# A change to a kernel

A Trainium2 kernel in raw Bass. Each change is traced through the code before it is run; then its result is given, and at the end why.

## The inputs

From the reference program:

~~~python
D_MODEL = 1024
BATCH = 1
SEQ = 1024
DEPTH = 2
GRID_W = 64
CTX_LEN = 256
N_MIXERS = 3
HEAD_DIM = 64
ROT_FREQS = HEAD_DIM // 4
ROPE_THETA = 10000.0
Q_BLOCK = 128
DIFF_HEADS = D_MODEL // (2 * HEAD_DIM)
DIFF_V_DIM = 2 * HEAD_DIM
SWA_Q_HEADS = D_MODEL // HEAD_DIM
SWA_KV_HEADS = 4
SWA_GROUP = SWA_Q_HEADS // SWA_KV_HEADS
WINDOW = 128
FOURIER_GROUPS = 4
FOURIER_GROUP_DIM = D_MODEL // FOURIER_GROUPS
N_GROUPS = 4
EXPERTS_PER_GROUP = 8
N_EXPERTS = N_GROUPS * EXPERTS_PER_GROUP
TOP_K = 2
D_EXPERT = 512
MOE_BLOCK = 128
EPS = 1e-6
NEG_INF = -1e30
kernel_name = 'hybrid_diffusion_trunk_diffattn_swa_fnet_hmoe'
_drawn_inputs = setup_inputs
def setup_inputs(seed: int = 0) -> dict:
    key = jax.random.key(seed)
    ks = iter(jax.random.split(key, 40))
    def nrm(shape, scale):
        return scale * jax.random.normal(next(ks), shape, jnp.float32)
    d = D_MODEL
    n_a = len(range(0, DEPTH, N_MIXERS))
    n_b = len(range(1, DEPTH, N_MIXERS))
    n_f = len(range(2, DEPTH, N_MIXERS))
    return {
        'x': nrm((BATCH, SEQ, d), 1.0),
        'c': nrm((BATCH, d), 1.0),
        'ctx': nrm((BATCH, CTX_LEN, d), 1.0),
        'c_ctx': nrm((d,), 1.0),
        'ada_w': nrm((DEPTH, d, 6 * d), 0.5 * d ** -0.5),
        'ada_b': nrm((DEPTH, 6 * d), 0.02),
        'norm1_g': 1.0 + nrm((DEPTH, d), 0.05),
        'norm2_g': 1.0 + nrm((DEPTH, d), 0.05),
        'a_wqkv': nrm((n_a, d, 3 * DIFF_HEADS * 2 * HEAD_DIM), d ** -0.5),
        'a_wo': nrm((n_a, DIFF_HEADS * DIFF_V_DIM, d), (DIFF_HEADS * DIFF_V_DIM) ** -0.5),
        'a_q_norm': 1.0 + nrm((n_a, HEAD_DIM), 0.05),
        'a_k_norm': 1.0 + nrm((n_a, HEAD_DIM), 0.05),
        'a_lambda_q1': nrm((n_a, HEAD_DIM), 0.1),
        'a_lambda_k1': nrm((n_a, HEAD_DIM), 0.1),
        'a_lambda_q2': nrm((n_a, HEAD_DIM), 0.1),
        'a_lambda_k2': nrm((n_a, HEAD_DIM), 0.1),
        'a_subln_g': 1.0 + nrm((n_a, DIFF_V_DIM), 0.05),
        'b_wqkv': nrm((n_b, d, (SWA_Q_HEADS + 2 * SWA_KV_HEADS) * HEAD_DIM), d ** -0.5),
        'b_wo': nrm((n_b, SWA_Q_HEADS * HEAD_DIM, d), (SWA_Q_HEADS * HEAD_DIM) ** -0.5),
        'b_q_norm': 1.0 + nrm((n_b, HEAD_DIM), 0.05),
        'b_k_norm': 1.0 + nrm((n_b, HEAD_DIM), 0.05),
        'b_sink': nrm((n_b, SWA_Q_HEADS), 0.5),
        'f_wo': nrm((n_f, d, d), d ** -0.5),
        'r_w1': nrm((DEPTH, d, N_GROUPS), d ** -0.5),
        'r_b1': nrm((DEPTH, N_GROUPS), 0.01),
        'r_w2': nrm((DEPTH, N_GROUPS, d, EXPERTS_PER_GROUP), d ** -0.5),
        'r_b2': nrm((DEPTH, N_GROUPS, EXPERTS_PER_GROUP), 0.01),
        'e_w13': nrm((DEPTH, N_EXPERTS, d, 2 * D_EXPERT), d ** -0.5),
        'e_w2': nrm((DEPTH, N_EXPERTS, D_EXPERT, d), D_EXPERT ** -0.5),
    }
def setup_inputs(seed=0):
    import zlib
    import numpy as np
    out = dict(_drawn_inputs(seed))
    spreads = {}
    factors = {'norm1_g': 4.963,
     'a_q_norm': 8.0,
     'a_k_norm': 8.0,
     'a_lambda_q1': 4.972,
     'a_lambda_q2': 8.0,
     'a_lambda_k2': 4.891,
     'a_subln_g': 3.336,
     'b_q_norm': 8.0,
     'b_k_norm': 8.0,
     'b_sink': 8.0,
     'r_b1': 8.0,
     'r_b2': 8.0}
    for name, (base, spread) in spreads.items():
        noise = np.random.default_rng([zlib.crc32(name.encode()), seed]).standard_normal(out[name].shape)
        drawn = base * np.exp(spread * noise) if base else spread * noise
        out[name] = __import__('jax').numpy.asarray(drawn.astype(out[name].dtype))
    for name, factor in factors.items():
        out[name] = (out[name] * factor).astype(out[name].dtype)
    return out
~~~

## The kernel

This version passes the check below. Parts that the changes do not touch are left out, as marked.

~~~python
import math
import concourse.bass as bass
from concourse import mybir
F32 = mybir.dt.float32
BF16 = mybir.dt.bfloat16
F32R = mybir.dt.float32r
I32 = mybir.dt.int32
ALU = mybir.AluOpType
ACT = mybir.ActivationFunctionType
AX = mybir.AxisListType.X
P = 128
D = 1024
KD = D // P
SEQ, CTX = 1024, 256
TX, TC = SEQ // P, CTX // P
# ... lines 16 to 18 left out
HD = 64
# ... lines 20 to 23 left out
NE = NG * EPG
# ... lines 25 to 29 left out
FIXED = [[16], [0, 1, 2]]
# ... lines 31 to 44 left out
def row_plan(l):
    order, own = row_order(l)
    units, first, at = [], [0] * NE, 0
    for r in order:
        first[r] = GRAIN * at
# ... lines 50 to 56 left out
    first[own] = P * len(units)
    return units, first, own
UNITS, FIRST, OWN = zip(*(row_plan(l) for l in range(2)))
assert all([r for r, at, size in UNITS[l][0]] == list(range(NE - len(FIXED[l]), NE)) for l in range(2))
NU = [len(units) for units in UNITS]
NBT = max(NU) + 1 + NFB + 1
EMPTY = 1 << 20
TILES = [TA, TX]
# ... lines 65 to 70 left out
def build(nc, x, c, ctx, c_ctx, ada_w, ada_b, norm1_g, norm2_g, a_wqkv, a_wo, a_q_norm, a_k_norm,
# ... lines 72 to 119 left out
        def __init__(self, tag, at=None):
# ... lines 121 to 127 left out
    psum = nc.alloc_psum_tensor("psum", [P, 8, HALF], F32)
# ... lines 129 to 139 left out
    class Chain:
        def __init__(self, name):
            self.sem, self.base, self.n = sem(name), 0, 0
        def link(self, eng, ins):
            self.n += 1
            ins.then_inc(self.sem, 1)
            eng.wait_ge(self.sem, self.base + self.n)
# ... lines 147 to 156 left out
    dvec, poolc = Chain("s_dve_chain"), Chain("s_pool_chain")
# ... lines 158 to 198 left out
    A = Arena("qkv", Q.at)
# ... lines 200 to 210 left out
    A = Arena("ada", after_qkv)
# ... lines 212 to 216 left out
    A = Arena("prep1", after_qkv)
    vstg = A("vstg", [P, TA, 256])
    A = Arena("tail", arena0_at + 178304)
# ... lines 220 to 223 left out
    A = Arena("prep")
# ... lines 225 to 283 left out
    def load_x(sp, l, t):
# ... lines 285 to 289 left out
        else:
            src = ctx[0, (t - TX) * P:(t - TX + 1) * P, :] if t >= TX else x[0, t * P:(t + 1) * P, :]
            if t >= 2:
                sp.wait_ge(s_pxn, t - 1)
            sp.dma_start(pxt0[:, t % 2], src).then_inc(s_px[t % 2], 16)
# ... lines 295 to 297 left out
    def sp_ahead(sp, l):
        sp.wait_ge(s_fbtab, l + 1)
        if l == 0:
            for t in range(2):
                load_x(sp, 1, t)
            for s in range(2):
                sp.dma_start(pg2[:, s], mod_d[0, s:s + 1, 5 * D:].broadcast_to([P, D])).then_inc(s_pg, 16)
# ... lines 305 to 346 left out
        for par in range(2):
# ... lines 348 to 369 left out
    def pe_front(pe, l):
# ... lines 371 to 419 left out
        for u in units:
            s = u.n
            first = s == 0
# ... lines 423 to 473 left out
    def act_small_loads(act, step):
        if step == 0:
            act.dma_start(sinks[:, :], b_sink.broadcast_to([P, 16])).then_inc(s_small, 16)
            act.dma_start(subg[:, :], a_subln_g.rearrange("o e -> e o")).then_inc(s_small, 16)
            for l in range(2):
                act.dma_start(brt[:, l, 0:NG], r_b1[l:l + 1, :].broadcast_to([P, NG])).then_inc(s_small, 16)
                act.dma_start(brt[:, l, NG:], r_b2[l:l + 1].rearrange("o g e -> o (g e)").broadcast_to([P, NE])).then_inc(s_small, 16)
# ... lines 481 to 487 left out
    def act_first_loads(act):
# ... lines 489 to 491 left out
        for dst, src in vecs:
            act.dma_start(dst, src.broadcast_to([P, HD])).then_inc(s_adabias, 16)
        act.wait_ge(s_adazero, 1)
        for l in range(2):
            for j in range(4):
                act.dma_start(adab[32 * j:32 * j + 2, 3 * l:3 * l + 3], ada_b[l:l + 1, :].rearrange("o (p j n) -> j o p n", p=3, j=4)[j].broadcast_to([2, 3, HALF])).then_inc(s_adabias, 16)
# ... lines 498 to 501 left out
    def act_front(act, l):
        units = UNIT[l]
        def weigh(t):
# ... lines 505 to 509 left out
            nc.scalar.activation(pu[:, t % 2], py2[:, t % 2, 0], ACT.Copy, scale=wsel[:, 0, tile:tile + 1]).then_inc(s_py0, 1)
# ... lines 511 to 527 left out
        def evac(u):
# ... lines 529 to 533 left out
            nc.scalar.activation(qstg[:, u.par, 0, 0:nb], psum[:, 2 + u.par, 0:nb * P].rearrange("p (b n) -> p b n", b=nb), ACT.Copy).then_inc(s_qhi, 1)
# ... lines 535 to 541 left out
        def take(u):
            act.wait_ge(s_qacc, u.U + 1)
            if u.kind == "v":
                at = (u.chunk - 4) * HALF
                nc.scalar.activation(V[:, u.t, at:at + HALF], psum[:, u.par, :], ACT.Copy).then_inc(s_qaccfree, 1)
# ... lines 547 to 602 left out
    def act_value_pairs(act):
        for g, (a, b) in enumerate(PAIRS):
# ... lines 605 to 607 left out
            nc.scalar.activation(vp[:, 0], psum[:, 7 * g % 4, :], ACT.Copy).then_inc(s_vc, 1)
    def pool_rstd(pool, dst, src, half, ready, request):
        settled(pool, *request)
        poolc.link(pool, nc.gpsimd.tensor_scalar(src, src, EPS, None, ALU.add))
        nc.gpsimd.tensor_tensor(dst, src, half, ALU.pow).then_inc(ready, 1)
    def pool_front(pool, l):
# ... lines 614 to 616 left out
        def rotate(u):
# ... lines 618 to 622 left out
            src = qxn[:, par, 0:heads * HD].rearrange("p (h a b f) -> p h a b f", a=2, b=2, f=16)
# ... lines 624 to 683 left out
    def dve_front(dve, l):
# ... lines 685 to 710 left out
        def low(u):
            if u.heads:
                m = u.heads // 2 * P
                dve.wait_ge(s_qhi, u.R + 1)
                nc.vector.tensor_tensor(qstg[:, u.par, 1].rearrange("p b n -> p (b n)")[:, 0:m], psum[:, 2 + u.par, 0:m],
                                        qstg[:, u.par, 0].bitcast(F32).rearrange("p b n -> p (b n)")[:, 0:m], ALU.subtract).then_inc(s_qev, 1)
        def rotate(u):
# ... lines 718 to 722 left out
            nc.vector.tensor_tensor(xn3, psum[:, par, 0:n].rearrange("p (h d) -> p h d", d=HD),
                                    qrs[:, par, 0:heads].unsqueeze(2).broadcast_to([P, heads, HD]), ALU.mult).then_inc(s_qxn, 1)
# ... lines 725 to 781 left out
    def dve_value_pairs(dve):
        V_ = nc.vector
# ... lines 784 to 803 left out
        V_.tensor_tensor(B12, B12, B11, ALU.subtract).then_inc(s_vd, 1)
        sums(1)
        for g, (a, b) in enumerate(PAIRS):
# ... lines 807 to 815 left out
            V_.tensor_tensor(A12, A12, vS[:, g % 2, 1], ALU.subtract).then_inc(s_vd, 1)
# ... lines 817 to 833 left out
    def load_router_columns(sp, l):
        for s in range(2 - l):
            for n, src in enumerate([mod_d[l, s, 4 * D:5 * D], mod_d[l, s, 3 * D:4 * D], norm2_g[l]]):
                sp.dma_start(rcol[:, s, n], src.rearrange("(k p) -> p k", p=P), allow_slow_non_contiguous=True).then_inc(s_rcol, 16)
# ... lines 838 to 843 left out
    A = Arena("out", after_V)
    oT = A("oT", [P, KD, NTOK])
    oT1 = nc.alloc_sbuf_tensor_at("out_oT1", [P, KD, SEQ], F32, offset=A.at - 4 * KD * SEQ)
    A = Arena("att0", A.at)
    KQ_AT = A.at
# ... lines 849 to 852 left out
        A.at = KQ_AT + (n + 1) * 8 * D * 4
# ... lines 854 to 871 left out
    A = Arena("att1")
# ... lines 873 to 875 left out
    A = Arena("att1b", KQ_AT)
# ... lines 877 to 891 left out
    def load_head(sp, h, only=None):
# ... lines 893 to 909 left out
    def load_q(sp, t, half):
        src = qk_d[4 * half:4 * half + 4, :, :, t * P:(t + 1) * P]
        for rows in range(2):
            for m in range(2):
                sp.dma_start(aq1[64 * rows:64 * rows + 64, half, m].bitcast(F32).rearrange("d u x n -> d (u x) n"),
                             src[:, :, 64 * m:64 * m + 64, :].rearrange("u x d n -> d (u x) n")).then_inc(s_aq[half], 16)
# ... lines 916 to 920 left out
        for par in range(2):
# ... lines 922 to 1016 left out
    def act_att0(act):
# ... lines 1018 to 1038 left out
        for n, (h, t) in enumerate(UNITS0):
# ... lines 1040 to 1044 left out
            nc.scalar.activation(aT0[:, n % 2, 0:4, :], psum[:, 6, 0:4 * P].rearrange("p (b n) -> p b n", n=P), ACT.Copy).then_inc(s_took[0], 1)
# ... lines 1046 to 1102 left out
    def pe_att1(pe):
        NU = len(UNITS1)
# ... lines 1105 to 1159 left out
    def act_att1(act):
        NU = len(UNITS1)
# ... lines 1162 to 1176 left out
        for n, (t, j) in enumerate(UNITS1):
            act.wait_ge(s_turn[0], N0 + n + 1)
            nc.scalar.activation(aT1[:, n % 2, 0:4, :], psum[:, 6, :].rearrange("p (b n) -> p b n", n=P), ACT.Copy).then_inc(s_took[0], 1)
# ... lines 1180 to 1182 left out
            if total > 8:
                nc.scalar.activation(aT1[:, n % 2, 8:total, :], psum[:, 6, 0:(total - 8) * P].rearrange("p (b n) -> p b n", n=P), ACT.Copy).then_inc(s_took[2], 1)
# ... lines 1185 to 1187 left out
    def dve_att1(dve):
        NU = len(UNITS1)
        def peak(n, m):
            if n >= NU:
# ... lines 1192 to 1195 left out
            dvec.link(dve, nc.vector.reduce_max(mx[:, n % 2, m:m + 1], psum[:, 3 * m:3 * m + 3, :].rearrange("p b n -> p (b n)")[:, 0:width], AX, negate=True))
            nc.vector.tensor_tensor(nmax[:, n % 2, m:m + 1], mx[:, n % 2, m:m + 1], negsink[:, h:h + 1], ALU.min).then_inc(s_nmax, 1)
        def weigh(n):
            if n >= NU:
# ... lines 1200 to 1202 left out
            dvec.link(dve, nc.vector.tensor_tensor(rden[:, q], den[:, q], es[:, q], ALU.add))
# ... lines 1204 to 1232 left out
    s_pinfree, s_y, s_x1, s_x1ss, s_x1rs, s_h, s_h2 = [sem(n) for n in ("s_pinfree", "s_y", "s_x1", "s_x1ss", "s_x1rs", "s_h", "s_h2")]
    s_h2t, s_h2ta, s_h2td, s_rl, s_rld = [sem(n) for n in ("s_h2t", "s_h2ta", "s_h2td", "s_rl", "s_rld")]
    s_x1st = [sem("s_x1st0"), sem("s_x1st1")]
    s_h2st = [sem("s_h2st0"), sem("s_h2st1")]
# ... lines 1237 to 1243 stand in the diff
    x1 = A("x1", [P, 2, D])
    xsq = A("sq", [P, 2, D])
    hm = A("hm", [P, 2, D])
    h2 = A("h2", [P, 2, D])
    xt1 = nc.alloc_sbuf_tensor_at("post_xt1", [P, 2, D], F32, offset=KQ_AT + 2 * D * 4)
    assert A.at <= KQ_AT + 8 * D * 4
    R = Arena("route", arena0_at + 178304)
    chosen = R("chosen", [P, 2, TA, NE])
    both = R("both", [P, TA, NE])
# ... lines 1253 to 1257 left out
    parts_ = R("parts", [P, 3, TA])
# ... lines 1259 to 1266 left out
    A = Arena("postc", KQ_AT + 16 * D * 4)
    h2T = A("h2T", [P, 2, KD, P])
    xss = A("ss", [P, 2])
    xrs = A("rs", [P, 2])
    bc1 = A("bc1", [P, 1, 4, D])
    wrs = A("wrs", [P, 2, KD, NG + NE])
# ... lines 1273 to 1279 stand in the diff
    fixany = R("fixany", [P, 2, NE])
    headrow = R("headrow", [P, 2, 3])
    headval = R("headval", [P, 2, TA, 2], BF16)
    def sp_post(sp, l):
        def step(t, par):
            T = TA * l + t
            if l:
                src = xs_d[ds(t * P, P), :]
            else:
                src = ctx[0, (t - TX) * P:(t - TX + 1) * P, :] if isinstance(t, int) and t >= TX else x[0, ds(t * P, P), :]
            sp.wait_ge(s_pinfree, T + 1)
            sp.dma_start(XT[l][:, par], src).then_inc(s_pin[par], 16)
# ... lines 1292 to 1304 stand in the diff
        def turn(T, par):
            pe.wait_ge(s_x1, T + 3)
            pe.wait_ge(s_h2ta, T + 1)
            pe.wait_ge(s_h2td, T + 1)
            for k in range(KD):
                ins = nc.tensor.transpose(psum[:, 4 + k // 4, (k % 4) * P:(k % 4 + 1) * P], x1[:, par, k * P:(k + 1) * P], ident)
# ... lines 1311 to 1351 left out
    def dve_pick(dve, l, t):
        V_ = nc.vector
        L = lambda ins: dvec.link(dve, ins)
# ... lines 1355 to 1369 left out
        V_.tensor_tensor(edist[:, t:t + 1], tops[:, 2:3], tops[:, 1:2], ALU.subtract)
# ... lines 1371 to 1373 left out
    def dve_fixed(dve, l):
        far, first, count = 1e6, float(FIXED[l][0]), float(len(FIXED[l]))
        for number, place in ((iota[:, 0:NE], fixrow[:, :]), (col(0), fixcol[:, :])):
            w = place.shape[1]
            nc.vector.tensor_scalar(fixany[:, 0, 0:w], number, first, None, ALU.is_ge)
            dvec.link(dve, nc.vector.tensor_scalar(fixany[:, 1, 0:w], number, first + count, None, ALU.is_lt))
            dvec.link(dve, nc.vector.tensor_tensor(fixany[:, 0, 0:w], fixany[:, 0, 0:w], fixany[:, 1, 0:w], ALU.mult))
            dvec.link(dve, nc.vector.tensor_scalar(fixany[:, 1, 0:w], number, far, far, ALU.mult, ALU.add))
            dvec.link(dve, nc.vector.tensor_tensor(fixany[:, 0, 0:w], fixany[:, 0, 0:w], fixany[:, 1, 0:w], ALU.mult))
            dvec.link(dve, nc.vector.tensor_tensor(place, fixany[:, 0, 0:w], number, ALU.add))
        for n, r in enumerate(range(NE - len(FIXED[l]), NE)):
            nc.vector.memset(headrow[:, 0, n:n + 1], float(GRAIN * ROOM[l][r]))
            nc.vector.memset(headrow[:, 1, n:n + 1], float(FIRST[l][r] + 1))
        for q in range(2):
            nc.vector.tensor_copy(headval[:, q, :, 0], col(1 + q).broadcast_to([P, TA]))
            ins = nc.vector.tensor_copy(headval[:, q, :, 1], cst[:, C_TOK:C_TOK + TA])
        dvec.link(dve, ins)
    def dve_post(dve, l):
        for n in range(2):
            nc.vector.tensor_copy(rowmap[:, n], col(3 + 2 * l + n).broadcast_to([P, P]))
        nc.vector.tensor_copy(expmap[:, :], col(0).broadcast_to([P, P]))
        dvec.link(dve, nc.vector.memset(pre[:, 0], 0.0))
# ... lines 1396 to 1400 left out
        def router_weights(s):
            col_of = lambda n: rcol[:, s, n].unsqueeze(2).broadcast_to([P, KD, NG + NE])
            dve.wait_ge(s_rcol, 96 + 48 * l)
            dvec.link(dve, nc.vector.scalar_tensor_tensor(rcol[:, s, 0], rcol[:, s, 0], 1.0, rcol[:, s, 2], ALU.add, ALU.mult))
            nc.vector.tensor_tensor(wrs[:, s], wrt[:, l], col_of(0), ALU.mult)
            dvec.link(dve, nc.vector.tensor_tensor(wsh[:, s], wrt[:, l], col_of(1), ALU.mult))
# ... lines 1407 to 1410 left out
        def upper(T, par):
            dve.wait_ge(s_h2t, T + 1)
# ... lines 1413 to 1423 stand in the diff
            nc.vector.scalar_tensor_tensor(logits[:, t, :], psum[:, 6 + par, 0:NG + NE], xrs[:, par:par + 1], rbias[:, s], ALU.mult, ALU.add).then_inc(s_rld, 1)
            dve.wait_ge(s_rld, T + 3)
        def step(t, par):
            T = TA * l + t
            s = int(t >= TX)
# ... lines 1429 to 1440 stand in the diff
            upper(T, par)
            if begin:
                dve.wait_ge(s_bcd, 1 + s + 2 * l)
            last = t == TILES[l] - 1
# ... lines 1445 to 1448 left out
            if last:
                ins.then_inc(s_rtp, 1)
            else:
                dvec.link(dve, ins)
# ... lines 1453 to 1457 left out
    def act_post(act, l):
        if l == 0:
            for s in s_x1st + s_h2st:
                act.sem_inc(s, 16)
            act.sem_inc(s_h2ta, 1)
        def lower(t, par):
            T = TA * l + t
            act.wait_ge(s_h2t, T + 1)
            nc.scalar.activation(h2T[:, par, 0:4, :], psum[:, 4, :].rearrange("p (b n) -> p b n", b=4), ACT.Copy).then_inc(s_h2ta, 1)
            act.wait_ge(s_h2, T + 1)
            act.dma_start(h2_d[ds(t * P, P), :], h2[:, par]).then_inc(s_h2st[par], 16)
        def step(t, par):
            T = TA * l + t
            act.wait_ge(s_x1, T + 3)
            if l:
                act.wait_ge(s_h2, T - 1)
            nc.scalar.activation((hm if l else xsq)[:, par], x1[:, par], ACT.Square, scale=1 / 32, accum_out=xss[:, par:par + 1]).then_inc(s_x1ss, 1)
            act.dma_start(xs_d[ds(t * P, P), :], x1[:, par]).then_inc(s_x1st[par], 16)
            lower(t, par)
        tile_steps(act, TILES[l], step)
    def pool_post(pool, l):
        def step(t, par):
            T = TA * l + t
            pool_rstd(pool, xrs[:, par:par + 1], xss[:, par:par + 1], neghalf[:, 0:1], s_x1rs, (s_x1ss, T + 1))
        tile_steps(pool, TILES[l], step, poolc, 1)
# ... lines 1483 to 1489 stand in the diff
    xg = M("xg", [P, 2, D])
    xT = M("xT", [P, KD, P])
# ... lines 1492 to 1503 left out
    A = Arena("route1", M_X + 4 * D)
# ... lines 1505 to 1524 left out
    fbn = R("fbn", [P, 2, NE])
# ... lines 1526 to 1530 left out
    def dve_route(dve, l):
        nt, fb0 = TILES[l], NU[l]
        V_ = nc.vector
        L = lambda ins: dvec.link(dve, ins)
        small = slice(0, NE)
        tp, tm = 10 * l, 8 * l
        f0, nf = FIXED[l][0], len(FIXED[l])
        dve.wait_ge(s_rtm, tm + 1)
        headrank = psum[:, 6, 0:nt * nf].rearrange("p (t f) -> p t f", f=nf)
        row = lambda n: headrow[:, n, 0:nf].unsqueeze(1).broadcast_to([P, nt, nf])
# ... lines 1541 to 1551 left out
        for q in range(2):
            V_.tensor_tensor(onlane[:, q, 0:nt], iota.unsqueeze(1).broadcast_to([P, nt, P]),
                             headlane[:, q, 0:nt].unsqueeze(2).broadcast_to([P, nt, P]), ALU.is_equal).then_inc(s_rtp, 1)
        dve.wait_ge(s_rtm, tm + 2)
        V_.scalar_tensor_tensor(key[:, :], psum[:, 1, 0:NE], float(NE), fixrow[:, :], ALU.mult, ALU.subtract)
        L(V_.scalar_tensor_tensor(keycol[small], psum[small, 3, 0:1], float(NE), fixcol[small], ALU.mult, ALU.subtract))
# ... lines 1558 to 1562 left out
        V_.tensor_scalar(headtab[:, 1:2], psum[:, 2, 1:2], 0.0, float(EMPTY), ALU.is_equal, ALU.mult)
        L(V_.tensor_scalar(headtab[:, 0:1], psum[:, 2, 1:2], 256.0, -256.0, ALU.mult, ALU.add))
        L(V_.tensor_tensor(headtab[:, 0:1], psum[:, 2, 0:1], headtab[:, 0:1], ALU.add))
        L(V_.tensor_tensor(headtab[:, 0:1], headtab[:, 0:1], headtab[:, 1:2], ALU.add))
        L(V_.tensor_copy(rowtab[:, 0:1], headtab[:, 0:1]))
        V_.tensor_scalar(toktab[:, 0:1], rowtab[:, 0:1], 1, None, ALU.arith_shift_right).then_inc(s_rtp, 1)
        dve.wait_ge(s_rtm, tm + 4)
        V_.tensor_scalar(byrank[small], psum[small, 4, 0:NE], col(0)[small], None, ALU.is_equal).then_inc(s_rtp, 1)
        dve.wait_ge(s_rtm, tm + 5)
        L(V_.tensor_copy(exptab[:, 0:NE], psum[:, 5, 0:NE]))
        dve.sem_inc(s_exptab, 1)
        dve.wait_ge(s_rtm, tm + 6)
        every = lambda row: row.unsqueeze(1).broadcast_to([P, nt, NE])
        rank = psum[:, 7, 0:nt * NE].rearrange("p (t e) -> p t e", e=NE)
        p3 = placed[:, 0:nt]
        b3 = beyond[:, 0:nt]
        L(V_.tensor_copy(fbn[:, 1], psum[:, 6, NE:2 * NE]))
        V_.tensor_copy(ends[:, :], psum[:, 6, 0:NE])
        L(V_.tensor_tensor(fbn[:, 0], psum[:, 1, 0:NE], fbn[:, 1], ALU.subtract))
        L(V_.tensor_scalar(fbn[:, 0], fbn[:, 0], 0.0, float(P - 1), ALU.max, ALU.add))
        L(V_.tensor_copy(fbi[:, 0], fbn[:, 0]))
        L(V_.tensor_scalar(fbi[:, 1], fbi[:, 0], 7, None, ALU.arith_shift_right))
        L(V_.tensor_copy(fbn[:, 0], fbi[:, 1]))
        L(V_.tensor_tensor_scan(cum[:, :], ones[:, 0:NE], fbn[:, 0], 0.0, ALU.mult, ALU.add))
        V_.tensor_scalar(blkcount[:, l:l + 1], cum[:, NE - 1:NE], 1.0, None, ALU.add)
# ... lines 1588 to 1594 stand in the diff
        L(V_.tensor_tensor(p3, rank, b3, ALU.add))
        for q in range(2):
            ins = V_.tensor_tensor(mine[:, q, 0:nt], chosen[:, q, 0:nt], p3, ALU.mult)
# ... lines 1598 to 1605 left out
        for q in range(2):
            ins = V_.tensor_tensor(onblk[:, q, 0:nt], iota[:, 0:NBT].unsqueeze(1).broadcast_to([P, nt, NBT]),
                                   blkf[:, q, 0:nt].unsqueeze(2).broadcast_to([P, nt, NBT]), ALU.is_equal)
            ins.then_inc(s_rt, 1)
        dve.wait_ge(s_rt, 2 * (l + 1))
        for q in range(2):
            V_.tensor_tensor(value[:, q, 0:nt, 1], onblk[:, q, 0:nt], cst[:, C_TOK:C_TOK + nt].unsqueeze(2).broadcast_to([P, nt, NBT]), ALU.mult)
            V_.tensor_tensor(onlane[:, q, 0:nt], iota.unsqueeze(1).broadcast_to([P, nt, P]),
                             lane[:, q, 0:nt].unsqueeze(2).broadcast_to([P, nt, P]), ALU.is_equal).then_inc(s_rtp, 1)
# ... lines 1615 to 1617 left out
        V_.tensor_scalar(table[:, 1, rest], tile, 0.0, float(EMPTY), ALU.is_equal, ALU.mult)
        L(V_.tensor_scalar(table[:, 0, rest], tile, 256.0, -256.0, ALU.mult, ALU.add))
        L(V_.tensor_tensor(table[:, 0, rest], code, table[:, 0, rest], ALU.add))
# ... lines 1621 to 1629 stand in the diff
        L = lambda ins: dvec.link(dve, ins)
        u = lambda n: parts_[:, n, 0:nt]
        dve.wait_ge(s_rta, 2 * l + 1)
# ... lines 1633 to 1638 left out
    def dve_fallback_table(dve, l):
        V_ = nc.vector
        L = lambda ins: dvec.link(dve, ins)
        L(V_.tensor_tensor(cmp_[:, :, :], cum[:, :].unsqueeze(1).broadcast_to([P, NFB, NE]),
                           iota[:, 0:NFB].unsqueeze(2).broadcast_to([P, NFB, NE]), ALU.is_le))
# ... lines 1644 to 1647 left out
    def act_route(act, l):
# ... lines 1649 to 1652 left out
        act_take_x(act, UBASE[l] + l)
        act.wait_ge(s_rt, 2 * (l + 1))
        for q in range(2):
            ins = nc.scalar.activation(value[:, q, 0:nt, 0], onblk[:, q, 0:nt], ACT.Copy, scale=col(1 + q))
        ins.then_inc(s_rta, 1)
# ... lines 1658 to 1663 stand in the diff
        if l == 0:
            pool.dma_start(xg[0:16, 0, 0:P], consts[0:16, 0:P]).then_inc(s_ys[0], 16)
            pool.wait_ge(s_ys[0], 16)
    def pe_route(pe, l):
        nt, tp = TILES[l], 10 * l
        f0, nf = FIXED[l][0], len(FIXED[l])
# ... lines 1670 to 1692 left out
        nc.tensor.matmul(rank, rowmap[small, 0], byrank[small].unsqueeze(1).broadcast_to([NE, nt, NE]), start=False, stop=True).then_inc(s_rtm, 1)
# ... lines 1694 to 1703 left out
    s_xg = [sem("s_xg0"), sem("s_xg1")]
    s_ys = [sem("s_ys0"), sem("s_ys1")]
    s_xt, s_xta, s_xtd, s_gate, s_sil, s_hh, s_ht, s_hte, s_y0, s_ya, s_yd, s_xz = [
# ... lines 1707 to 1727 stand in the diff
                        if (r, piece) not in chunk[l]:
                            chunk[l][r, piece] = count
                            new.append((count, r, piece))
                            count += 1
                        done[chunk[l][r, piece]] = (l, n, what)
                    steps[1] += 1
                    ready[l, n, what] = steps[1]
                plan.append((l, i, new))
        return plan, chunk, ready, {n: ready[at] for n, at in done.items()}, count
# ... lines 1737 to 1747 stand in the diff
        w2v = e_w2[l].rearrange("e (p k) f -> p e k f", p=P)
        experts = {}
        for pl, i, new in PLAN:
            for n, r, piece in new:
                if pl != l or not first <= n - CHUNKS[0] * l < last:
                    continue
                if r not in experts:
                    experts[r] = sp.value_load(exptab[0:1, r:r + 1], min_val=0, max_val=NE - 1)
                if n >= RING:
                    sp.wait_ge(s_used, FREED[n - RING])
                e = experts[r]
                src = w2v[:, ds(e, 1), :, :] if piece == 2 else w13v[:, ds(e, 1), 4 * piece:4 * piece + 4, :]
# ... lines 1760 to 1781 stand in the diff
        def gather(i):
            if i > nu:
                return
            if i >= 2:
                pool.wait_ge(s_xt, 2 * (xbase + i - 1))
            pool.indirect_dma_start(xg[:, i % 2], None, h2_d, bass.IndirectOffsetOnAxis(toktab[:, i:i + 1], 0),
                                    bounds_check=NTOK - 1, oob_is_err=False).then_inc(s_xg[i % 2], 16)
# ... lines 1789 to 1793 left out
        for s in s_h2st:
            pool.wait_ge(s, post_stored(l))
# ... lines 1796 to 1800 left out
        for i in range(nu):
# ... lines 1802 to 1804 left out
        scatter(nu - 1)
        pool_fallback(pool, l)
        for par in range(2):
            pool.wait_ge(s_ys[par], 16 + 16 * ys_count(l, par) if par == 0 else 16 * ys_count(l, par))
    def ys_count(l, par):
        return sum((NU[n] + 1 - par) // 2 for n in range(l + 1))
    def xg_count(l, i):
        return 16 * ((NU[0] + 2 - i % 2) // 2 * l + i // 2 + 1)
    def pe_moe(pe, l):
        nu, base, xbase = NU[l], UBASE[l], UBASE[l] + l
        def turn_x(i):
            pe.wait_ge(s_xg[i % 2], xg_count(l, i))
            cols = xg[:, i % 2].rearrange("p (c k) -> p k c", k=KD)
            for half in range(2):
                for k in range(4 * half, 4 * half + 4):
                    ins = nc.tensor.transpose(psum[:, 2 + half, (k % 4) * P:(k % 4 + 1) * P], cols[:, k], ident)
                ins.then_inc(s_xt, 1)
# ... lines 1822 to 1826 left out
        def arrived(i, piece):
            for r, at, size in UNITS[l][i]:
                n = CHUNK[l][r, piece]
                pe.wait_ge(s_ring[slot_of(n)], 16 * loads_of(n))
        def gate_up(i, between=None):
            pe.wait_ge(s_xta, xbase + i + 1)
            pe.wait_ge(s_xtd, xbase + i + 1)
            for half in range(2):
                arrived(i, half)
                for k in range(4):
                    for bank in range(2):
                        for r, part in columns(i):
                            ins = nc.tensor.matmul(psum[part, bank, :], xT[:, 4 * half + k, part], ring[:, slot_of(CHUNK[l][r, half]), k, bank * DE:(bank + 1) * DE],
# ... lines 1840 to 1845 left out
        def down(i):
            pe.wait_ge(s_hte, base + i + 1)
            if base + i:
                pe.wait_ge(s_ya, base + i)
                pe.wait_ge(s_yd, base + i)
            arrived(i, 2)
            for h in range(2):
                for k in range(4):
                    for r, part in columns(i):
                        ins = nc.tensor.matmul(psum[part, 5 + h, :], hT2[:, k, part], ring[:, slot_of(CHUNK[l][r, 2]), k, h * HALF:(h + 1) * HALF],
                                               start=(k == 0), stop=(k == 3))
                ins.then_inc(s_used if h else s_y0, 1)
        def turn_h(i):
            pe.wait_ge(s_hh, base + i + 1)
            cols = hh[:, :].rearrange("p (c k) -> p k c", k=4)
            for k in range(4):
                ins = nc.tensor.transpose(psum[:, 4, k * P:(k + 1) * P], cols[:, k], ident)
            ins.then_inc(s_ht, 1)
        pe_idle(12, 3)
        turn_x(0)
# ... lines 1866 to 1874 stand in the diff
    def used_by(l, i, what):
        return READY[l, i, what]
    def act_moe(act, l):
        nu, base, xbase = NU[l], UBASE[l], UBASE[l] + l
        def take_x(i):
            act.wait_ge(s_xt, 2 * (xbase + i) + 1)
            nc.scalar.activation(xT[:, 0:4, :], psum[:, 2, :].rearrange("p (b n) -> p b n", b=4), ACT.Copy).then_inc(s_xta, 1)
# ... lines 1882 to 1886 left out
        def take_y(i):
            act.wait_ge(s_used, used_by(l, i, "down"))
            if ys_need(l, i):
                act.wait_ge(s_ys[i % 2], ys_need(l, i))
            nc.scalar.activation(yo[:, i % 2, HALF:], psum[:, 6, :], ACT.Copy).then_inc(s_ya, 1)
        for i in range(nu + 1):
            if i < nu:
                silu(i)
                take_x(i + 1)
            if i and l == 0:
                take_y(i - 1)
        act_fallback(act, l)
    def ys_need(l, i):
        before = (NU[0] + 1 - i % 2) // 2 * l + i // 2
        return 16 * before + 16 * (i % 2 == 0) if before else 0
    def dve_moe(dve, l):
        nu, base, xbase = NU[l], UBASE[l], UBASE[l] + l
        def take_x(i):
            dve.wait_ge(s_xt, 2 * (xbase + i) + 2)
            nc.vector.tensor_copy(xT[:, 4:8, :], psum[:, 3, :].rearrange("p (b n) -> p b n", b=4)).then_inc(s_xtd, 1)
        def multiply(i):
            dve.wait_ge(s_sil, base + i + 1)
            dve.wait_ge(s_used, used_by(l, i, "up"))
            nc.vector.tensor_tensor(hh[:, :], psum[:, 1, :], sg[:, :], ALU.mult).then_inc(s_hh, 1)
        def take_h(i):
            dve.wait_ge(s_ht, base + i + 1)
            nc.vector.tensor_copy(hT2[:, :, :], psum[:, 4, :].rearrange("p (b n) -> p b n", b=4)).then_inc(s_hte, 1)
        def take_y(i):
            dve.wait_ge(s_y0, base + i + 1)
            if ys_need(l, i):
                dve.wait_ge(s_ys[i % 2], ys_need(l, i))
            if l == 0:
                nc.vector.tensor_copy(yo[:, i % 2, 0:HALF], psum[:, 5, :]).then_inc(s_yd, 1)
            else:
                dve.wait_ge(s_fg, 16)
# ... lines 1922 to 1935 stand in the diff
    s_ow = [sem("s_ow0"), sem("s_ow1")]
    s_ox, s_ope, s_oea, s_oed, s_oys, s_oidx = [sem(n) for n in ("s_ox", "s_ope", "s_oea", "s_oed", "s_oys", "s_oidx")]
    s_ow2, s_fg = sem("s_ow2"), sem("s_fg")
    counts = {}
    def fallback_loop(eng, l, body):
        n = eng.value_load(blkcount[0:1, l:l + 1], min_val=1, max_val=NFB + 1)
        n = eng.snap(n, min_val=1, max_val=NFB + 1)
        before = counts.get((eng, 0), 0)
# ... lines 1944 to 1948 left out
    def sp_fallback(sp, l):
        w13v = e_w13[l].rearrange("e (p k) f -> p e k f", p=P)
# ... lines 1951 to 1965 left out
    def pool_fallback(pool, l):
        par = NU[l] % 2
        pool.wait_ge(s_xt, 2 * (UBASE[l] + NU[l] + l + 1))
        def body(b, B):
            nc.gpsimd.tensor_copy(gidx[:, :], toktab[:, ds(b + NU[l] + 1, 1)])
            nc.gpsimd.tensor_copy(sidx[:, :], rowtab[:, ds(b + NU[l], 1)]).then_inc(s_oidx, 1)
# ... lines 1972 to 1981 left out
    def pe_fallback(pe, l):
        nu, base = NU[l], UBASE[l]
        par = nu % 2
        pe.wait_ge(s_xta, base + nu + l + 1)
        pe.wait_ge(s_xtd, base + nu + l + 1)
        def body(b, B):
# ... lines 1988 to 2008 left out
            pe.wait_ge(s_ya, base + nu)
            pe.wait_ge(s_yd, base + nu)
# ... lines 2011 to 2015 left out
    def act_fallback(act, l):
        if l == 0:
            act.sem_inc(s_oea, 3)
        def body(b, B):
# ... lines 2020 to 2022 left out
            nc.scalar.activation(xT[:, 0:4, :], psum[:, 2, :].rearrange("p (b n) -> p b n", b=4), ACT.Copy).then_inc(s_oea, 1)
            act.wait_ge(s_ope, 4 * B + 8)
            if l == 0:
                nc.scalar.activation(yof[:, HALF:], psum[:, 6, :], ACT.Copy).then_inc(s_oea, 1)
# ... lines 2027 to 2029 left out
    def dve_fallback(dve, l):
        if l == 0:
            dve.sem_inc(s_oed, 4)
        def body(b, B):
# ... lines 2034 to 2036 left out
            nc.vector.tensor_copy(xT[:, 4:8, :], psum[:, 3, :].rearrange("p (b n) -> p b n", b=4)).then_inc(s_oed, 1)
# ... lines 2038 to 2048 left out
    A = Arena("last")
# ... lines 2050 to 2056 left out
    def last_ahead(sp):
        for t in range(3):
            sp.dma_start(fxa[:, t], xs_d[t * P:(t + 1) * P, :]).then_inc(s_fin[0], 16)
        sp.wait_ge(s_used, used_by(1, len(UNITS[1]) - 1, "down"))
# ... lines 2061 to 2065 left out
    def act_last(act):
        for t in range(TX):
            act.wait_ge(s_fyin[t], 16)
            nc.scalar.activation(fu[:, t], fy[:, t, 0], ACT.Copy, scale=wsel[:, 0, t:t + 1]).then_inc(s_fw, 1)
# ... lines 2070 to 2086 left out
    with nc.Block() as block:
        @block.sync
        def _(sp):
            for l in range(2):
# ... lines 2091 to 2097 stand in the diff
            sp_last(sp)
        @block.gpsimd
        def _(pool):
# ... lines 2101 to 2136 left out
_INS = ["x", "c", "ctx", "c_ctx", "ada_w", "ada_b", "norm1_g", "norm2_g", "a_wqkv", "a_wo", "a_q_norm", "a_k_norm",
        "a_lambda_q1", "a_lambda_k1", "a_lambda_q2", "a_lambda_k2", "a_subln_g", "b_wqkv", "b_wo", "b_q_norm",
        "b_k_norm", "b_sink", "r_w1", "r_b1", "r_w2", "r_b2", "e_w13", "e_w2"]
# ... lines 2140 to 2186 left out
~~~

## The check

Each version is built for the chip and then run in the instruction-level simulator with its race detector on. The run must end, and the outputs must be finite and agree with the reference within bounds. A version can fail by a data race, a semaphore race, a deadlock, NaN or inf, wrong values, a read of memory that it has not written, or a refusal by the build. The simulator fills memory that was never written with NaN and refuses most reads of bytes that still belong to an earlier tile.

## Change 1, to the kernel above

~~~diff
--- before.py
+++ after.py
@@ -1237,7 +1237,8 @@
     s_bc, s_bcd = [sem("s_bc0"), sem("s_bc1")], sem("s_bcd")
     s_wrs, s_rsh = sem("s_wrs"), sem("s_rsh")
     A = Arena("post")
-    bc = A("bc", [P, 2, 4, D])
+    bc = A("bc", [P, 4, D])
+    A.at += 4 * 4 * D
     xt = A("xt", [P, 2, D])
     assert A.at <= after_V
     A = Arena("postb", KQ_AT)
@@ -1273,7 +1274,9 @@
     wsh = A("wsh", [P, 2, KD, NG + NE])
     wshsum = A("wshsum", [P, 2, NG + NE])
     rbias = A("rbias", [P, 2, NG + NE])
-    BC, XT = [bc, bc1], [xt, xt1]
+    XT = [xt, xt1]
+    def rows_of(l, s, n):
+        return bc1[:, 0, n] if l or s else bc[:, n]
     assert A.at <= arena0_at + 178304
     fixrow = R("fixrow", [P, NE])
     fixcol = R("fixcol", [P, 1])
@@ -1292,13 +1295,16 @@
             if isinstance(t, int) and t < 2 - l:
                 for n, src in enumerate([mod_d[l, t:t + 1, 2 * D:3 * D], mod_d[l, t:t + 1, 3 * D:4 * D],
                                          mod_d[l, t:t + 1, 4 * D:5 * D], norm2_g[l:l + 1, :]]):
-                    sp.dma_start(BC[l][:, t, n], src.broadcast_to([P, D])).then_inc(s_bc[t], 16)
-            if l and t == 1:
-                sp_moe_fixed(sp, 0, EARLY)
+                    sp.dma_start(rows_of(l, t, n), src.broadcast_to([P, D])).then_inc(s_bc[t], 16)
+            if t == 1:
+                sp_moe_fixed(sp, l, [1, 0][l], [2, 3][l])
         tile_steps(sp, TILES[l], step)
         if l:
             sp.wait_ge(s_y, TA + TX)
-            sp_moe_fixed(sp, EARLY, AHEAD)
+            sp_moe_fixed(sp, l, 3, AHEAD[l])
+        else:
+            sp.wait_ge(s_h2, TX)
+            sp_moe_fixed(sp, l, 0, 1)
     def pin_count(T, par):
         return 8 * (T - par + 2)
     def pe_post(pe, l):
@@ -1413,11 +1419,11 @@
             nc.vector.tensor_copy(h2T[:, par, 4:8, :], psum[:, 5, :].rearrange("p (b n) -> p b n", b=4)).then_inc(s_h2td, 1)
         def scaled(T, par, s):
             dve.wait_ge(s_x1rs, T + 1)
-            nc.vector.scalar_tensor_tensor(hm[:, par], x1[:, par], xrs[:, par:par + 1], BC[l][:, s, 2], ALU.mult, ALU.mult).then_inc(s_h, 1)
+            nc.vector.scalar_tensor_tensor(hm[:, par], x1[:, par], xrs[:, par:par + 1], rows_of(l, s, 2), ALU.mult, ALU.mult).then_inc(s_h, 1)
         def shifted(T, par, s):
             dve.wait_ge(s_h, T + 1)
             dve.wait_ge(s_h2st[par], 8 * (T - par + 2))
-            nc.vector.tensor_tensor(h2[:, par], hm[:, par], BC[l][:, s, 1], ALU.add).then_inc(s_h2, 1)
+            nc.vector.tensor_tensor(h2[:, par], hm[:, par], rows_of(l, s, 1), ALU.add).then_inc(s_h2, 1)
         def logit(T, t, par, s):
             dve.wait_ge(s_rl, T + 1)
             dve.wait_ge(s_wrs, 3 + 3 * l + s)
@@ -1429,12 +1435,12 @@
             begin = t in (0, TX)
             if begin:
                 dve.wait_ge(s_bc[s], 64 * (1 + l))
-                nc.vector.scalar_tensor_tensor(BC[l][:, s, 2], BC[l][:, s, 2], 1.0, BC[l][:, s, 3], ALU.add, ALU.mult).then_inc(s_bcd, 1)
+                nc.vector.scalar_tensor_tensor(rows_of(l, s, 2), rows_of(l, s, 2), 1.0, rows_of(l, s, 3), ALU.add, ALU.mult).then_inc(s_bcd, 1)
             dve.wait_ge(s_pin[par], pin_count(T, par))
             dve.wait_ge(s_y, T + 1)
             dve.wait_ge(s_x1st[par], 8 * (T - par + 2))
             y = psum[:, 2 * par:2 * par + 2, :].rearrange("p b n -> p (b n)")
-            dvec.link(dve, nc.vector.tensor_tensor(x1[:, par], y, BC[l][:, s, 0], ALU.mult))
+            dvec.link(dve, nc.vector.tensor_tensor(x1[:, par], y, rows_of(l, s, 0), ALU.mult))
             dvec.link(dve, nc.vector.tensor_tensor(x1[:, par], x1[:, par], XT[l][:, par], ALU.add))
             dve.sem_inc(s_x1, 1)
             dve.sem_inc(s_pinfree, 1)
@@ -1483,7 +1489,6 @@
     s_rt, s_rta, s_rtp, s_rtm, s_exptab = sem("s_rt"), sem("s_rta"), sem("s_rtp"), sem("s_rtm"), sem("s_exptab")
     s_fbtab = sem("s_fbtab")
     RING = 9
-    HEAD = [4, 9]
     M = Arena("moe")
     ring = M("ring", [P, RING, 4, D])
     after_ring = M.at
@@ -1588,7 +1593,6 @@
         L(V_.tensor_tensor(delta[:, :], cum[:, :], fbn[:, 0], ALU.subtract))
         L(V_.tensor_scalar(delta[:, :], delta[:, :], float(P), float(P * (fb0 + 1)), ALU.mult, ALU.add))
         L(V_.tensor_tensor(delta[:, :], delta[:, :], ends[:, :], ALU.subtract))
-        dve_take_x(dve, UBASE[l] + l)
         dve.wait_ge(s_rtm, tm + 7)
         L(V_.tensor_tensor(b3, rank, every(ends[:, :]), ALU.is_ge))
         L(V_.tensor_tensor(b3, b3, every(delta[:, :]), ALU.mult))
@@ -1621,9 +1625,6 @@
         L(V_.tensor_tensor(table[:, 0, rest], table[:, 0, rest], table[:, 1, rest], ALU.add))
         L(V_.tensor_copy(rowtab[:, rest], table[:, 0, rest]))
         V_.tensor_scalar(toktab[:, rest], rowtab[:, rest], 1, None, ALU.arith_shift_right).then_inc(s_rtp, 1)
-    def dve_take_x(dve, X):
-        dve.wait_ge(s_xt, 2 * X + 2)
-        nc.vector.tensor_copy(xT[:, 4:8, :], psum[:, 3, :].rearrange("p (b n) -> p b n", b=4)).then_inc(s_xtd, 1)
     def dve_shares(dve, l):
         nt = TILES[l]
         V_ = nc.vector
@@ -1658,6 +1659,8 @@
     def act_take_x(act, X):
         act.wait_ge(s_xt, 2 * X + 1)
         nc.scalar.activation(xT[:, 0:4, :], psum[:, 2, :].rearrange("p (b n) -> p b n", b=4), ACT.Copy).then_inc(s_xta, 1)
+        act.wait_ge(s_xt, 2 * X + 2)
+        nc.scalar.activation(xT[:, 4:8, :], psum[:, 3, :].rearrange("p (b n) -> p b n", b=4), ACT.Copy).then_inc(s_xtd, 1)
     def pool_route(pool, l):
         nc.gpsimd.memset(xg[:, :, :], 0.0).then_inc(s_xz, 1)
         pool.wait_ge(s_xz, l + 1)
@@ -1707,21 +1710,23 @@
         sem(n) for n in ("s_xt", "s_xta", "s_xtd", "s_gate", "s_sil", "s_hh", "s_ht", "s_hte", "s_y0", "s_ya", "s_yd", "s_xz")]
     UBASE = [0, NU[0]]
     SLOTS = [0, 1, 2, 7, 8, 3, 4, 5, 6]
-    EARLY, AHEAD = 3, 6
+    AHEAD, BEFORE_TABLE = [2, 6], [7, 10]
     def slot_of(n):
         return n % RING if n < CHUNKS[0] else SLOTS[(n - CHUNKS[0]) % RING]
     def loads_of(n):
         if n < CHUNKS[0]:
             return n // RING + 1
         return (CHUNKS[0] - slot_of(n) + RING - 1) // RING + (n - CHUNKS[0]) // RING + 1
+    def downs_at(i):
+        return {0: [0], 1: []}.get(i, [i - 1])
     def chunk_plan():
         plan, chunk, ready, done = [], [{}, {}], {}, {}
         steps, count = [0, 0], 0
         for l in range(2):
             for i in range(NU[l] + 1):
                 new = []
-                parts = {"half0": (i, 0), "up": (i, 1), "down": (i - 1, 2)}
-                for what, (n, piece) in parts.items():
+                parts = [("half0", i, 0), ("up", i, 1)] + [("down", n, 2) for n in downs_at(i)]
+                for what, n, piece in parts:
                     if not 0 <= n < NU[l]:
                         continue
                     for r, at, size in UNITS[l][n]:
@@ -1737,11 +1742,11 @@
     PLAN, CHUNK, READY, FREED, _ = chunk_plan()
     CHUNKS = [3 * (NE - 1) * (l + 1) for l in range(2)]
     assert _ == CHUNKS[1]
-    def sp_moe_fixed(sp, first, last):
-        for n, r, piece in PLAN[NU[0] + 1][2][first:last]:
-            e = FIXED[1][r - NE + len(FIXED[1])]
+    def sp_moe_fixed(sp, l, first, last):
+        for n, r, piece in PLAN[(NU[0] + 1) * l][2][first:last]:
+            e = FIXED[l][r - NE + len(FIXED[l])]
             assert piece < 2
-            src = e_w13[1, e].rearrange("(p k) f -> p k f", p=P)[:, 4 * piece:4 * piece + 4, :]
+            src = e_w13[l, e].rearrange("(p k) f -> p k f", p=P)[:, 4 * piece:4 * piece + 4, :]
             sp.dma_start(ring[:, slot_of(n)], src).then_inc(s_ring[slot_of(n)], 16)
     def sp_moe_loads(sp, l, first, last):
         w13v = e_w13[l].rearrange("e (p k) f -> p e k f", p=P)
@@ -1760,22 +1765,16 @@
                 sp.dma_start(ring[:, slot_of(n)].rearrange("p k f -> p (k f)"), src.rearrange("p o k f -> p (o k f)")).then_inc(s_ring[slot_of(n)], 16)
     def post_stored(l):
         return 16 + 16 * (TA // 2 if l == 0 else (TA + TX) // 2)
-    def sp_moe_first(sp, l):
+    def sp_moe(sp, l):
+        for s in s_x1st + s_h2st:
+            sp.wait_ge(s, post_stored(l))
+        sp.wait_ge(s_xg[0], xg_count(l, 0))
+        sp.wait_ge(s_exptab, l + 1)
+        sp_moe_loads(sp, l, AHEAD[l], BEFORE_TABLE[l])
+        sp.wait_ge(s_xg[1], xg_count(l, 1))
         if l:
-            for s in s_x1st + s_h2st:
-                sp.wait_ge(s, post_stored(l))
-        sp.wait_ge(s_exptab, l + 1)
-        sp_moe_loads(sp, l, AHEAD * l, HEAD[l])
-    def sp_moe(sp, l):
-        if l == 0:
-            for s in s_x1st + s_h2st:
-                sp.wait_ge(s, post_stored(l))
-        sp.wait_ge(s_xg[0], xg_count(l, 0))
-        sp_moe_loads(sp, l, HEAD[l], HEAD[l] + 2)
-        if l:
-            sp.wait_ge(s_xg[1], xg_count(l, 1))
             sp.dma_start(fg[:, :], mod_d[1, 0:1, 5 * D:].broadcast_to([P, D])).then_inc(s_fg, 16)
-        sp_moe_loads(sp, l, HEAD[l] + 2, 10 ** 6)
+        sp_moe_loads(sp, l, BEFORE_TABLE[l], 10 ** 6)
         sp_fallback(sp, l)
     def pool_moe(pool, l):
         nu, base, xbase = NU[l], UBASE[l], UBASE[l] + l
@@ -1866,9 +1865,15 @@
         for i in range(nu + 1):
             if i < nu:
                 gate_up(i, (lambda: pe_tables(pe, l)) if i == 0 else None)
+            if i == 0:
+                turn_h(0)
+                down(0)
+                turn_x(1)
+                continue
+            if i < nu:
                 turn_x(i + 1)
-            if i:
-                down(i - 1)
+            for n in downs_at(i):
+                down(n)
             if i < nu:
                 turn_h(i)
         pe_fallback(pe, l)
@@ -1922,14 +1927,16 @@
                 nc.vector.tensor_tensor(yo[:, i % 2, 0:HALF], psum[:, 5, :], fg[:, 0:HALF], ALU.mult).then_inc(s_yd, 1)
                 dve.wait_ge(s_used, used_by(l, i, "down"))
                 nc.vector.tensor_tensor(yo[:, i % 2, HALF:], psum[:, 6, :], fg[:, HALF:], ALU.mult).then_inc(s_ya, 1)
+        multiply(0)
+        take_h(0)
         dve_shares(dve, l)
         dve_fallback_table(dve, l)
-        for i in range(nu + 1):
+        take_x(1)
+        for i in range(1, nu + 1):
             if i < nu:
                 multiply(i)
                 take_x(i + 1)
-            if i:
-                take_y(i - 1)
+            take_y(i - 1)
             if i < nu:
                 take_h(i)
         dve_fallback(dve, l)
@@ -2091,7 +2098,6 @@
                 for part in (sp_front, sp_att, sp_post):
                     part(sp, l)
                     phase_end(sp)
-                sp_moe_first(sp, l)
                 sp_moe(sp, l)
                 sp_ahead(sp, l)
                 phase_end(sp)
~~~

### Trace

1. Hunks in order.
- `bc` shrinks to `[P, 4, D]`; a 16 KiB gap follows, then `xt`.
- `rows_of` puts layer 0's context rows in `bc1`.
- SP posts fixed loads for both layers: layer 0 chunk 1 at `t == 1`, chunk 0 after `s_h2 >= TX`.
- DVE post reads go through `rows_of`.
- `HEAD` goes; `dve_take_x` goes; `act_take_x` also copies bank 3 and increments `s_xtd`.
- `AHEAD` becomes a list, `BEFORE_TABLE` and `downs_at` are new; the chunk plan, `sp_moe_fixed` and `sp_moe` follow them.
- PE and DVE MoE peel unit 0, with `dve_shares` and `dve_fallback_table` after `take_h(0)`; the `sp_moe_first` call goes.

2. Addresses. One ring slot is 4·1024·4 = 16384 bytes. `bc` takes offsets 0 to 16383, the gap 16384 to 32767, and `xt` starts at 32768, where it was before (2·4·4096 = 32768). `Arena("post")` and `Arena("moe")` both take the default base. Slot 0 is therefore `bc`, slot 1 is the gap, and slot 2 contains `xt`. Does chunk 1's early load hit live data? It goes to slot 1, which no post tensor now uses, and the region belonged to `bc` in the same phase before. Closed.

3. Chunk 0 goes to slot 0 over `bc`. The last readers are tile 7's row 0 (a `dvec.link`), row 2 (`s_h`) and row 1, whose instruction increments `s_h2` to 8. `shifted` waits `s_h, T + 1` before that increment. SP waits `s_h2 >= TX` = 8. Tiles 8 and 9 have `s = 1` and read `bc1`. The overwrite is ordered after every read of `bc`.

4. Is `bc1` filled before it is read, and is it free in layer 0? SP at `t = 1` writes four rows with `s_bc[1]` += 64; DVE at tile 8 waits `s_bc[1] >= 64`. Layer 1 writes only `s_bc[0]`, reaching 128, the wait's `64 * (1 + l)`. `bc1` lies between `h2T` and `wrs`, both used in layer 0, and its size is unchanged. The attention tensors in left-out lines belong to the phase before `phase_end`. No conflict appears in the printed lines.

5. Fixed indices. `UNITS[0][0]` holds only r = 31, so plan entry 0 has chunks 0 (half0), 1 (up), 2 (down). Slices `[1:2]` and `[0:1]` give pieces 1 and 0, passing `assert piece < 2`; `FIXED[0][31 - 32 + 1]` is 16. Layer 1 uses entry `NU[0] + 1`: slices 0 to 3 and 3 to 6 are three half0 and three up chunks, going to slots 0,1,2 and 7,8,3 as before. Chunks 6 to 8 are now the down pieces, and are loaded through `exptab`.

6. The plan against PE. Plan order: h0, u0, d0, h1, u1, h2, u2, d1. PE trips: i=0 gives `gate_up(0)`, `turn_h(0)`, `down(0)`, `turn_x(1)`, then `continue`; i=1 gives `gate_up(1)`, `turn_x(2)`, no down, `turn_h(1)`; i=2 gives `gate_up(2)`, `turn_x(3)`, `down(1)`, `turn_h(2)`; i=nu gives `down(nu-1)`. The count `s_used` follows the same order, so `READY` and `FREED` agree. Each unit is downed once.

7. Can the ring starve? Layer 1's unit 0 needs exactly nine chunks, one per slot. Chunk 9 waits `FREED[0]`, the first half0 use, unless that expert reaches into unit 1. The assert fixes unit 0's members; whether a row crosses into unit 1 is decided in left-out lines 50 to 56. In layer 1, SP issues chunk 9 before waiting on `s_xg[1]`, but half0 of unit 0 depends neither on that gather nor on `fg`. No printed cycle. Layer 0 loads 2 to 6, then waits for gather 1; the table comes from `gate_up(0)`'s `between`, needing at most chunks 0 and 1, both loaded.

8. SP's waits. `post_stored`, `s_xg[0]` and `s_exptab` all precede the first MoE load, so removal of `sp_moe_first` loses no guard; slots 2 to 6 over post tensors are loaded later than before. `s_xg[1] >= 16` in layer 0 cannot be filled by gather 3, since that waits `s_xt` from `turn_x(1)`, which itself waits gather 1. Closed.

9. `s_xtd` now has two incrementing engines. ACT brings it to xbase+1 after `s_xt >= 2X+2`. DVE's next increment, in `take_x(1)`, waits on `turn_x(1)`, issued after PE waited `s_xtd >= xbase+1` in `gate_up(0)`. In layer 1 ACT's increment follows `turn_x(0)`, which follows PE's wait `base + nu + l + 1` in `pe_fallback`. The increments are totally ordered. Legality: ACT reads fp32 PSUM and writes SBUF, allowed.

10. Bank 3 is read by DVE at `keycol`, earlier than `toktab[:, 0:1]`; the first gather needs that table and `turn_x(0)` needs the gather. PE's write of banks 2 and 3 and ACT's reads follow it. `xT` is 8·128·4 = 4096 bytes, and `route1` starts at `M_X + 4 * D`, consistent with lying just beyond it. DVE no longer waits `s_xt` before `b3`; `b3` still has its own wait `tm + 7`. `onlane` is rewritten after `tm + 4` to `tm + 7`, past the head matmuls.

11. Could the peeled DVE order deadlock? `multiply(0)` needs `s_sil`; ACT reaches `silu(0)` after `act_route`, whose printed end is the `s_rta` increment, with no wait on shares. `dve_shares` waits `s_rta >= 2l+1`, already produced by `act_route`. `turn_h(0)` needs `s_hh`, `down(0)` needs `s_hte`, and both come before the shares. `down(0)` in layer 1 waits `s_ya`, `s_yd >= NU[0]`, met by layer 0. `take_x(1)` then meets `turn_x(1)`. ACT: `silu(0)`, `take_x(1)`, `silu(1)`. No cycle.

12. Reuse in the peeled part. `take_h(1)` rewrites `hT2` after `s_ht = base+2`; `turn_h(1)` comes after `down(0)`, and the Trainium skill (TensorE: Matmul & The Clock Gate) says matmuls start and complete in program order. Bank 4 is rewritten after PE waited `s_hte >= base+1`. `down(1)` waits `s_ya`, `s_yd >= base+1`, so banks 5 and 6 are safe. `take_y` runs for 0 to nu-1.

13. Does `dve_fallback_table` write or `dve_shares` read memory under `hh` or `hT2`? `cmp_` and `parts_` follow `take_h(0)` while PE reads `hT2` in `down(0)`. `parts_` is in the `route` arena, away from the MoE one. The declaration of `cmp_` is left out, so an overlap cannot be read off. ACT's `sg` write was already concurrent with these helpers.

14. Weighing. The deepest new overwrite is chunk 0 over `bc`, closed by `sp.wait_ge(s_h2, TX)`. Two residual risks lie in left-out lines: `cmp_` against `hT2`, which would be a race, and a row crossing from unit 0, which could be a deadlock. Every printed line agrees, so the forecast is a pass.

Verdict before the run: it passes the check (chance of passing: 72 in 100).

### Result

The version failed with a data race.

~~~text
PsumBankConflict: PSUM bank conflict (core 0): PE WRITE(psum) and the earlier DVE READ(psum) both use PSUM bank 1, partitions 0-31, and nothing orders them: the earlier instruction is DVE instruction #1172 and engine PE is only synchronized with DVE instructions through #1168.
Prior Instruction I-19542 : DVE TensorTensor out=[dt.float32@route_fbn_174_set:[[64, 128], [1, 32]]] in=[dt.float32@psum_set+512:[[4096, 128], [1, 32]], dt.float32@route_fbn_174_set+32:[[64, 128], [1, 32]]] op=AluOpType.subtract  update:S[s_dve_chain]++1
Current Instruction I-9318 :  PE Matmult out=[dt.float32@psum_set+512:[[4096, 128], [1, 512]]] in=[dt.float32@moe_ring_142_set+512:[[36864, 128], [1, 512]], dt.float32@moe_xT_144_set:[[1024, 128], [1, 128]]] start_tensor_calc=True stop_tensor_calc=False tile_size=(128, 128) tile_position=(0, 0) 
~~~

## Trying a fix

The message sets a PE matmul of `gate_up(0)`, writing `psum[part, 1, :]`, against the earlier DVE read of bank 1, #1172: `fbn[:, 0]` from `psum[:, 1, 0:NE]` minus `fbn[:, 1]`. PE knows DVE only through #1168, likely `byrank` with its `s_rtp` increment. Before the change, `dve_take_x` stood after that subtraction, so the `s_xtd` wait in `gate_up` also ordered PE behind it. The added ACT increment of `s_xtd` needs only `turn_x(0)`, hence the first token table, and says nothing of the later DVE read. One repair gives PE a DVE signal past the subtraction. Moving the once-per-layer `s_exptab` increment behind that link supplies it without a new semaphore or changed count; PE waits for it between `turn_x(0)` and `gate_up(0)`. No other printed DVE route read of banks 0 or 1 follows it.

~~~diff
--- before.py
+++ after.py
@@ -1576,5 +1576,4 @@
         dve.wait_ge(s_rtm, tm + 5)
         L(V_.tensor_copy(exptab[:, 0:NE], psum[:, 5, 0:NE]))
-        dve.sem_inc(s_exptab, 1)
         dve.wait_ge(s_rtm, tm + 6)
         every = lambda row: row.unsqueeze(1).broadcast_to([P, nt, NE])
@@ -1585,4 +1584,5 @@
         V_.tensor_copy(ends[:, :], psum[:, 6, 0:NE])
         L(V_.tensor_tensor(fbn[:, 0], psum[:, 1, 0:NE], fbn[:, 1], ALU.subtract))
+        dve.sem_inc(s_exptab, 1)
         L(V_.tensor_scalar(fbn[:, 0], fbn[:, 0], 0.0, float(P - 1), ALU.max, ALU.add))
         L(V_.tensor_copy(fbi[:, 0], fbn[:, 0]))
@@ -1863,4 +1863,5 @@
         pe_idle(12, 3)
         turn_x(0)
+        pe.wait_ge(s_exptab, l + 1)
         for i in range(nu + 1):
             if i < nu:
~~~

The link completes the bank 1 read before `s_exptab` rises, and PE waits for `l + 1` before its first gate matmul. The signal needs `tm + 6`, which the old `dve_take_x` also needed before `gate_up(0)`, so no new cycle is visible. SP still sees a complete `exptab`. The main remaining risk is a second fault: `dve_shares` or `dve_fallback_table` may use left-out memory or banks reused by the peeled unit. A pass is more likely than not. Chance of passing: 70 in 100.

The patched version passed the check.

The run confirms the order between the bank 1 read and PE's first gate matmul in the simulator; the patched version was not run on a chip. The patch cures the fault. It also orders more than the fault needs: SP's loads through `exptab` now also wait for `tm + 6` and the subtraction, which they do not need. A separate semaphore raised after the subtraction, with PE waiting on it, would leave SP's signal where it was; that form was not run.

## Why change 1 failed

The rule is in the message and in the Trainium skill (PSUM — Partial Sum Buffer): two engines on one bank and quadrant must be ordered, and the hardware does not arbitrate. On a chip an overlap raises `PSUM_COLLISION`, and an early matmul could replace the counts; no run here shows how often either happens.

The trace in hindsight. Step 10 stopped short: its sentences about the lines that it names hold, but it examined the removed DVE wait only for banks 2 and 3, `xT`, `b3` and `onlane`: "DVE no longer waits `s_xt` before `b3`". It did not ask which earlier DVE reads the removed increment had published to PE. Step 9 showed that the increments are ordered among themselves, which holds, but the engine behind the first of them had changed.

Step 12 covered banks 4, 5 and 6 and skipped bank 1, so step 14's "Every printed line agrees" was false: the `fbn[:, 0]` line and the matmul in `gate_up` are both printed. Step 8's "all precede the first MoE load" is true only of the loads in `sp_moe`: `sp_moe_fixed` issues its chunks from `sp_post`, ahead of those waits. The reported race does not come from that.

The two residual risks of step 14, `cmp_` over `hT2` and a row crossing out of unit 0, are untouched by the repair, and the patched version passed; no run shows either as a fault.

To carry over. When a semaphore increment moves from one engine to another, list every earlier read and write by the old engine that the waiter relied on, in SBUF and in PSUM, and find an ordering that covers each before the waiter's first access that conflicts with it. Accesses conflict when they touch the same bytes and one of them writes, or, between two engines, when they touch the same PSUM bank and quadrant, even if both only read.
